# A change to a kernel

A Trainium2 kernel in raw Bass. Each change is traced through the code before it is run; then its result is given, and at the end why.

## The inputs

From the reference program:

~~~python
D_MODEL = 2048
BATCH = 1
SEQ = 256
DEPTH = 1
N_MIXERS = 2
HEAD_DIM = 128
GDN_QK_HEADS = D_MODEL // HEAD_DIM
GDN_V_HEADS = 2 * GDN_QK_HEADS
GDN_CONV = 4
GDN_CHUNK = 64
GDN_DQK = GDN_QK_HEADS * HEAD_DIM
GDN_DV = GDN_V_HEADS * HEAD_DIM
GDN_CONV_CH = 2 * GDN_DQK + GDN_DV
GDN_IN = GDN_CONV_CH + GDN_DV + 2 * GDN_V_HEADS
NSA_Q_HEADS = D_MODEL // HEAD_DIM
NSA_KV_HEADS = NSA_Q_HEADS // 4
NSA_GROUP = NSA_Q_HEADS // NSA_KV_HEADS
N_BRANCH = 3
CMP_LEN = 32
CMP_STRIDE = 16
SLC_LEN = 64
SLC_TOP = 16
WINDOW = 512
NSA_QBLOCK = 64
NSA_DQ = NSA_Q_HEADS * HEAD_DIM
NSA_DKV = NSA_KV_HEADS * HEAD_DIM
NSA_IN = NSA_DQ + 6 * NSA_DKV + NSA_Q_HEADS * N_BRANCH
_FF_RAW = -(-8 * D_MODEL // 3)
D_FF = -(-_FF_RAW // 256) * 256
ROPE_THETA = 10000.0
POS_OFFSET_MAX = 32768
LN_EPS = 1e-5
NORM_EPS = 1e-6
ALPHA_DN = (2 * DEPTH) ** 0.25
BETA_DN = (8 * DEPTH) ** -0.25
CHUNK = 64
CONV_WIDTH = D_MODEL
CONV_K = 3
SSM_WIDTH = D_MODEL // 2
SSM_GROUP = 16
SSM_STATE = 64
def setup_inputs(seed=0):
    out = dict(first_inputs(seed))
    for name, value in second_inputs(seed + 1).items():
        if name != "x":
            out[name + "_2"] = value
    return out
def setup_inputs(seed=0):
    import zlib
    import numpy as np
    out = dict(_drawn_inputs(seed))
    spreads = {}
    factors = {'mod_b': 4.884,
     'ln_b': 3.617,
     'gdn_norm_w': 3.353,
     'norm_g_2': 5.887,
     'a_re_2': 64.0,
     'a_im_2': 64.0,
     'log_dt_2': 64.0,
     'b_re_2': 64.0,
     'b_im_2': 64.0,
     'c_re_2': 64.0,
     'c_im_2': 64.0,
     'b_glu_2': 200.0,
     'final_g_2': 22.039,
     'd_skip_2': 4.817,
     'w_glu_2': 7.005,
     'w_out_b_2': 4.262}
    for name, (base, spread) in spreads.items():
        noise = np.random.default_rng([zlib.crc32(name.encode()), seed]).standard_normal(out[name].shape)
        drawn = base * np.exp(spread * noise) if base else spread * noise
        out[name] = __import__('jax').numpy.asarray(drawn.astype(out[name].dtype))
    for name, factor in factors.items():
        out[name] = (out[name] * factor).astype(out[name].dtype)
    return out
~~~

## The kernel

This version passes the check below. Parts that the changes do not touch are left out, as marked.

~~~python
import math
from contextlib import ExitStack
import concourse.bass as bass
import concourse.mybir as mybir
F32 = mybir.dt.float32
F32R = mybir.dt.float32r
ALU = mybir.AluOpType
ACT = mybir.ActivationFunctionType
P = 128
T = 256
TT = T // P
D = 2048
KD = D // P
NH = 32
NQK = 16
NIT = NQK // 2
VH = 4
GQ, GK, GV, GZ, GB, GA = 0, 2048, 4096, 8192, 12288, 12320
FF = 5632
KF = FF // P
PAIRS = 32
ALPHA = 2.0 ** 0.25
LN_EPS = 1e-5
EPS = 1e-6
LEVELS = (2, 4, 8, 16, 32)
BIG = -1.0e30
V_MODB, V_C, V_FG = 0, 96, 112
V_LNG, V_LNB, V_NG, V_CW2 = 128, 160, 192, 208
V_CW = 256
V_NW, V_BGLU, V_DSK = 512, 513, 521
V_ROWS = (128, 128, 128, 128, 17)
def order(*names):
    return {n: i + 1 for i, n in enumerate(names)}
# ... lines 34 to 40 stand in the diff
LN_QSCALE = -0.5 * math.log(128.0)
N_VEC = 12
NCH = 24
N_GDN = NCH * (NIT + 1)
RING = 3
PAUSE = (1, 4)
CK_FF = 40
CK_FB = CK_FF + 16
CK_FD = CK_FB + 24 * (KF // 4 - 1)
CK_HYB = CK_FD + 8
CK_MIX = CK_HYB + 32
CK_GA = CK_MIX + 128
CK_GLU = CK_GA + 8
CK_TAIL = CK_GLU + 8
CK_LAST = CK_TAIL + 3 * 28
CK_O = CK_LAST + 20
CK_END = CK_O + 32
AHEAD = 3
W_GDN = 128 * (NIT + 1)
def out_chunk(t):
    if t < 8:
        return t // 4, 12 + t % 4, t % 4 == 3
    return 2 + (t - 8) // 16, (t - 8) % 16, (t - 8) % 16 == 15
FIRST = [(g, 2 * c + i) for c in range(4) for g in range(3) for i in range(2)]
def chunk_of(g, n):
    return FIRST[n] if isinstance(g, int) and g == 0 else (n // 8, n % 8)
def gdn_bytes(g, n):
    return sum(32 if chunk_of(g, m)[0] == 0 else 16 for m in range(n % 4, n + 1, 4))
C_V, C_BG, C_CG, C_ZA, C_U, C_ZB, C_GA, C_GB = 0, 2048, 4096, 6144, 8192, 9216, 10240, 12288
MAGIC = 12582912.0
LN2_HI = 0.693359375
LN2_LO = math.log(2.0) - LN2_HI
TURN = (6.28125, 0.0019350051879882812, 2 * math.pi - 6.28125 - 0.0019350051879882812)
AO0 = 2
N_CST = 1 + 4 + 1 + 1 + 7
A0 = {"vec": 2, "cond": 3, "x3": 7, "beta": 8, "sp": 10, "tok": 13}
V0 = {"cw": 1, "gc": 2, "tok": 3}
MOD_SEQ = [c + 4 * i for c in range(4) for i in range(2)]
def build(nc, A, out):
    ctx = ExitStack()
    with ctx:
        def sb(name, shape, dt=F32):
            return ctx.enter_context(nc.sbuf_tensor(name, shape, dt))
        def sem(name):
            return ctx.enter_context(nc.semaphore(name))
        ident = sb("ident", [P, P])
        ones = sb("ones", [P, P])
        mneg = sb("mneg", [P, P])
        m1t = sb("m1t", [P, P])
        masks = sb("masks", [P, 6, P])
        msk = {s: masks[:, i, :] for i, s in enumerate(LEVELS + (64,))}
        vc = sb("vc", [P, 640])
        modt = sb("modt", [P, 96])
        cst = sb("cst", [P, 4])
        sc1p = sb("sc1p", [P, KD])
        condt = sb("condt", [P, KD])
        x_at = nc.sbuf_base
        xT = sb("xT", [P, KD, T])
        h_at = nc.sbuf_base
        sb("hT", [P, KD, T])
        wr_at = nc.sbuf_base
        wr = sb("wr", [P, 10, 1024])
        ARENA = 31900
        arena_at = nc.sbuf_base
        arena = sb("arena", [P, ARENA])
        at = [0]
        def take(*shape):
            n = 1
            for s in shape:
                n *= s
            v = arena[:, at[0]:at[0] + n]
            at[0] += n
            assert at[0] <= ARENA, at
            names = "abcd"[:len(shape)]
            return v.rearrange(f"p ({' '.join(names)}) -> p {' '.join(names)}",
                               **{k: s for k, s in zip(names[:-1], shape[:-1])}) if len(shape) > 1 else v
        oT = take(NH, T)
        xtok = oT[:, 0:16, :].rearrange("p a b -> p (a b)").rearrange("p (t n) -> p t n", t=TT)
        vstage = oT[:, 16:19, :].rearrange("p a b -> p (a b)")[:, 0:640].rearrange("p (t n) -> p t n", t=5)
        mw = [take(4, 512) for _ in range(2)]
        acc = take(2, 512)
        acc2 = mw[0][:, 0:2, :]
        mod_at = [at[0] + 2048 * i for i in range(3)]
# ... lines 124 to 129 left out
        tb_at = at[0]
# ... lines 131 to 134 left out
        db_at = at[0]
        dTb = take(8, P)
        lTb = take(8, P)
        mod_at.append(at[0])
        aTb = take(8, P)
        vtok = take(8, P)
        kg_at = at[0]
# ... lines 142 to 172 left out
        at[0] = 0
# ... lines 174 to 177 left out
        lnb_at = at[0]
# ... lines 179 to 181 left out
        assert at[0] == A1
        at[0] = B2
# ... lines 184 to 195 left out
        small_at = at[0]
# ... lines 197 to 203 left out
        at[0] = -(-at[0] // 8) * 8
        wx_at = at[0]
# ... lines 206 to 213 left out
        at[0] = 0
# ... lines 215 to 217 left out
        ya_at = at[0]
        yaT = take(KD, T)
        assert at[0] <= A1
        at[0] = B1
# ... lines 222 to 225 left out
        cg_at = at[0]
        cgb = take(4, T)
        cvb = take(4, T)
        m_at = at[0]
# ... lines 230 to 234 left out
        gb_at = at[0]
        ucur = [take(T) for _ in range(2)]
        assert at[0] <= small_at and gb_at + 4 * T <= small_at
# ... lines 238 to 244 left out
        at[0] = 0
        glu = take(8, T)
        gat = take(4, T)
        assert at[0] <= ya_at
        at[0] = gb_at
# ... lines 250 to 276 left out
        s_v = sem("s_v")
# ... lines 278 to 479 left out
        def _(pool):
# ... lines 481 to 510 left out
            def row_load(it):
                rows = gate_rows.rearrange("h (c t) -> c h t", c=TT)[:, bass.ds(it * VH, VH), :]
                for c in range(TT):
                    pool.dma_start(rowb[:, c], rows[c].unsqueeze(0).broadcast_to([P, VH, P])).then_inc(s_row, 16)
            def batch(it, o_low=None):
                if o_low:
                    o_low(1)
                for t in range(2):
                    mod_load(it * 8 + 32, t)
                for t in range(1, 22):
                    if o_low and t < 6:
                        o_low(t + 1)
                    low(it + 1, t + 2)
                    if t == 7 and not o_low:
                        pool.wait_ge(s_v, it * len(VO) + VO["dt"])
                        row_load(it + 1)
                    if t == 4:
                        mod_load(it * 8 + 32, 2)
                    if t >= 8 and t % 2 == 0 and t <= 16:
                        mod_load(it * 8 + 32, t // 2 - 1)
                if not o_low:
                    for t in range(RING):
                        low(it + 2, t)
# ... lines 534 to 540 left out
            pool.sem_inc(s_low, 4)
# ... lines 542 to 555 left out
            pool.wait_ge(s_v, NIT * len(VO))
# ... lines 557 to 602 left out
            pool.sem_inc(s_tab, 1)
# ... lines 604 to 617 left out
        def _(pe):
# ... lines 619 to 646 left out
            pe.sem_inc(s_pk, RING)
            pe.sem_inc(s_ck, 4)
# ... lines 649 to 718 left out
            def delta(it):
                bp, bv, ba = it * len(PEO), it * len(VO), it * len(AO)
                def V(name): pe.wait_ge(s_v, bv + VO[name])
                def Ac(name): pe.wait_ge(s_a, ba + AO0 + AO[name])
                pe.wait_ge(s_sq1, it + 1)
                pe.wait_ge(s_v, bv)
# ... lines 725 to 735 left out
                V("qkn")
# ... lines 737 to 749 left out
                V("u2")
# ... lines 751 to 761 left out
                V("at")
# ... lines 763 to 765 left out
                for s in LEVELS:
# ... lines 767 to 830 left out
                pe.wait_ge(s_acc, it * 8 + 40)
# ... lines 832 to 894 left out
            for t in range(CK_FF):
# ... lines 896 to 905 left out
                if t == 4:
                    pe.wait_ge(s_v, NIT * len(VO))
# ... lines 908 to 952 left out
            def down(j, per, c, it):
                pe.wait_ge(s_hg, it + 1)
                for n in range(4):
                    pe.wait_ge(s_dn, it * 4 + (n + 1))
# ... lines 957 to 992 left out
            pe.sem_inc(s_yp, 8)
# ... lines 994 to 1040 left out
        def _(act):
# ... lines 1042 to 1101 left out
            def delta(it):
                bp, bv = it * len(PEO), it * len(VO)
                def PEw(name): act.wait_ge(s_pe, bp + PEO[name])
                def V(name): act.wait_ge(s_v, bv + VO[name])
# ... lines 1106 to 1129 left out
                for s in LEVELS:
# ... lines 1131 to 1174 left out
            def beside(j, taps=True):
                steps = delta(j)
                for t in range(1, 24):
                    if t < 6 and not taps:
# ... lines 1179 to 1181 left out
                    elif taps:
# ... lines 1183 to 1186 left out
                    if t == 8 and taps:
                        tap(j + 1, 0)
                    if t == 16 and taps:
# ... lines 1190 to 1194 left out
            def turn(j, more=None):
# ... lines 1196 to 1200 left out
                act.wait_ge(s_v, j * len(VO) + VO["og"])
# ... lines 1202 to 1226 left out
            act.wait_ge(s_v, NIT * len(VO))
# ... lines 1228 to 1274 left out
            def gates(j, per, c, it):
                used(j, per, c)
                if not isinstance(it, int):
                    act.wait_ge(s_hm, it)
# ... lines 1279 to 1294 left out
            for sem in (s_uz, s_uz, s_za, s_gb):
                act.sem_inc(sem, 1)
# ... lines 1297 to 1359 left out
            act.sem_inc(s_sq, 1)
# ... lines 1361 to 1364 left out
        def _(dve):
# ... lines 1366 to 1398 left out
                m.then_inc(s_h1, 1)
                dve.wait_ge(s_h2, c + 1)
                x4, h4, l4 = (b[:, 4 * c:4 * c + 4, :].rearrange("p a b -> p (a b)") for b in (xT, h_s[0], h_s[1]))
                v.tensor_tensor(l4, x4, h4.bitcast(F32), ALU.subtract).then_inc(s_h3, 1)
            def mod_half(base, t, half):
                if half == 0:
                    dve.wait_ge(s_mw[t % 2], base * 8 + (16 * (t // 2 + 1) - 8 * 32))
                for k in range(2 * half, 2 * half + 2):
                    kk = (t % 4) * 4 + k
                    dst = acc[:, (t // 4) % 2, :]
                    if kk == 0:
                        m = v.tensor_scalar(dst, mw[t % 2][:, k, :], condt[:, kk:kk + 1], None, ALU.mult)
                    else:
                        m = stt(out=dst, in0=mw[t % 2][:, k, :], scalar=condt[:, kk:kk + 1], in1=dst,
                                op0=ALU.mult, op1=ALU.add)
                    if k < 3:
                        link(m)
                if half == 1:
                    m.then_inc(s_acc, 1)
                    dve.wait_ge(s_acc, base + t + 1)
            dve.wait_ge(s_a0, A0["cond"])
            def gate_weights():
                dve.wait_ge(s_wb1, 1)
                v.tensor_tensor(wb[1][:, 0:1024], wba, wb[0][:, 0:1024].bitcast(F32), ALU.subtract)
                v.tensor_tensor(wb[1][:, 1024:NWB], wba[:, 0:96], wb[0][:, 1024:NWB].bitcast(F32), ALU.subtract)\
                    .then_inc(s_wb2, 1)
            for i in range(8):
                if i >= 2:
                    dve.wait_ge(s_p0, 6 + i - 2)
                hook = None
                if i == 1:
                    hook = gate_weights
                elif i and i % 2 == 0:
                    hook = lambda i=i: hidden_first(i // 2 - 1)
                mod_first(i, hook)
            hidden_first(3)
            dve.wait_ge(s_vv, 96)
            restart()
            cwv = vc[:, V_CW:V_CW + 256].rearrange("p (a t) -> p a t", a=4)
            def taps(g):
                link(v.tensor_copy(cwc[:, :, 0:2], cwv[:, :, bass.ds(g * 2, 2)]))
                link(v.tensor_copy(cwc[:, :, 2:4], cwv[:, :, bass.ds(g * 2 + 16, 2)]))
                return v.tensor_copy(cwc[:, :, 4:8], cwv[:, :, bass.ds(g * 4 + 32, 4)])
            taps(0).then_inc(s_v0, 1)
            dve.wait_ge(s_a0, A0["sp"])
            gxv = lambda r: gx[0:NH, r, :]
            link(stt(out=gxv(1), in0=aT[0:NH], scalar=0.0, in1=bT[0:NH], op0=ALU.max, op1=ALU.add))
            link(v.tensor_scalar(gxv(1), gxv(1), alog[0:NH, 2:3], -1.0, ALU.mult, ALU.mult))
            link(v.memset(gxv(0), 1.0))
            for c in range(TT):
                link(v.tensor_tensor_scan(gx[0:NH, 3, c * P:(c + 1) * P], gx[0:NH, 0, c * P:(c + 1) * P],
                                          gx[0:NH, 1, c * P:(c + 1) * P], 0.0, ALU.mult, ALU.add))
            v.tensor_scalar(gx[0:NH, 0, 0:P], gx[0:NH, 3, 0:P], -1.0, gx[0:NH, 3, P - 1:P], ALU.mult, ALU.add)\
                .then_inc(s_v0, 1)
            dve.wait_ge(s_a0, A0["tok"])
            v.tensor_scalar(tk[:, 5, :], tk[:, 4, :], -1.0, None, ALU.mult).then_inc(s_v0, 1)
            def conv(g, grp):
                for sh in range(1, 4):
                    if sh == 1:
                        dve.wait_ge(s_cv, g * 8 + 4 * grp + 4)
                    for n in range(4):
                        tile = grp * 4 + n
                        m = stt(out=pend[:, tile, sh:T], in0=pg[grp][:, n * T:(n + 1) * T - sh],
                                scalar=cwc[:, 3 - sh, tile:tile + 1], in1=pend[:, tile, sh:T],
                                op0=ALU.mult, op1=ALU.add)
                    if sh < 3:
                        link(m)
                    else:
                        m.then_inc(s_cd, 1)
                    yield
            def bc_heads(m):
                return m[:].unsqueeze(1).broadcast_to([P, 8, P])
            def delta(it, mods):
                bp, ba, bv = it * len(PEO), it * len(AO), it * len(VO)
                def PEw(name): dve.wait_ge(s_pe, bp + PEO[name])
                def Ac(name): dve.wait_ge(s_a, ba + AO0 + AO[name])
                def done(m): m.then_inc(s_v, 1)
                restart()
                dve.wait_ge(s_v0, V0["tok"])
                dve.wait_ge(s_qk, it + 1)
# ... lines 1479 to 1488 stand in the diff
                        n = c * VH + h
                        m = stt(out=dTb[:, n, :], in0=rowb[:, c, h], scalar=tkc[:, c, h:h + 1], in1=mneg[:],
                                op0=ALU.subtract, op1=ALU.min)
# ... lines 1492 to 1497 stand in the diff
                for c in range(TT):
                    for h in range(VH):
                        n, b = c * VH + h, c * 2 + h // 2
                        m = stt(out=lTb[:, n, :], in0=pd[0][:, b * P:(b + 1) * P], scalar=tkc[:, 2 + c, h:h + 1],
                                in1=dTb[:, n, :], op0=ALU.mult, op1=ALU.mult)
                done(m)
                dve.wait_ge(s_v, bv + VO["lt"])
                link(v.tensor_tensor(Ub, lTb, bc_heads(m1t), ALU.mult))
                done(v.tensor_tensor(Ub, bc_heads(ident), Ub, ALU.subtract))
                for b in range(4):
                    m = v.tensor_tensor(aTb[:, 2 * b:2 * b + 2, :],
                                        pd[0][:, 512 + b * P:512 + (b + 1) * P].unsqueeze(1).broadcast_to([P, 2, P]),
                                        dTb[:, 2 * b:2 * b + 2, :], ALU.mult)
                done(m)
                yield
                par = 0
                Xf, Tf, Uf = (b.rearrange("p a b -> p (a b)") for b in (Xb, Tb, Ub))
                for s in LEVELS:
                    PEw(f"x{s}")
                    done(v.tensor_tensor(Xb, pd[par][:].rearrange("p (a b) -> p a b", b=P), bc_heads(msk[s]), ALU.mult))
                    par ^= 1
                    yield
                    PEw(f"tx{s}")
                    done(v.tensor_tensor(Tf, Tf, pd[par][:], ALU.subtract))
                    if s == 2:
                        pass
                    par ^= 1
                    par ^= 1
                    yield
                PEw("x64")
                done(v.tensor_tensor(Xb, pd[par][:].rearrange("p (a b) -> p a b", b=P), bc_heads(msk[64]), ALU.mult))
                yield
                PEw("ux64")
                done(v.tensor_tensor(Uf, Uf, pd[0][:], ALU.subtract))
                yield
                PEw("o0")
                done(v.tensor_copy(ob[:, 0:VH, :].rearrange("p a b -> p (a b)"), pd[0][:, 512:1024]))
                yield
                PEw("r")
                for h in range(VH):
                    m = stt(out=rhs1[:, h, :], in0=pd[1][:, h * P:(h + 1) * P], scalar=tkc[:, 5, h:h + 1],
                            in1=vtok[:, VH + h, :], op0=ALU.mult, op1=ALU.add)
                done(m)
                yield
                PEw("o1")
                done(v.tensor_tensor(ob[:, VH:8, :].rearrange("p a b -> p (a b)"),
                                     ob[:, VH:8, :].rearrange("p a b -> p (a b)"), pd[1][:, 0:512], ALU.add))
                Ac("rstd")
                done(v.tensor_tensor(ob, ob, rstd.unsqueeze(2).broadcast_to([P, 8, P]), ALU.mult))
                yield
            def columns(it):
                def PEw(name): dve.wait_ge(s_pe, it * len(PEO) + PEO[name])
                PEw("mod")
                v.tensor_tensor(modt[:, bass.ds(it * 8 + 32, 8)], pd[1][:, 0:8],
                                vc[:, bass.ds(it * 8 + V_MODB + 32, 8)], ALU.add).then_inc(s_v, 1)
            def finish(it):
                def PEw(name): dve.wait_ge(s_pe, it * len(PEO) + PEO[name])
                PEw("otr")
                dve.wait_ge(s_a, it * len(AO) + AO0)
                for c in range(TT):
                    m = stt(out=oT[:, bass.ds(it * VH, VH), c * P:(c + 1) * P],
                            in0=pd[0][:, c * 512:(c + 1) * 512].rearrange("p (h t) -> p h t", h=VH),
                            scalar=vc[:, V_NW:V_NW + 1], in1=zT[:, :, c * P:(c + 1) * P], op0=ALU.mult, op1=ALU.mult)
                m.then_inc(s_v, 1)
            for grp in range(2):
                for _ in conv(0, grp):
                    pass
            def mods(base, t):
                if t == 0:
                    mod_half(base, 0, 0)
                if t < 15:
                    mod_half(base, (t + 1) // 2, (t + 1) % 2)
            with dve.Fori(0, NIT - 1) as j:
                steps = delta(j, True)
                for t in range(17):
                    next(steps, None)
                    if t == 4:
                        first = conv(j + 1, 0)
                    if 4 <= t < 7:
                        next(first)
# ... lines 1578 to 1581 left out
                    mods(j * 8 + 32, t)
# ... lines 1583 to 1596 left out
            dve.sem_inc(s_lc, 4)
# ... lines 1598 to 1601 left out
            for t in range(17):
                next(steps, None)
                mods(NIT * 8 + 24, t)
# ... lines 1605 to 1697 left out
            def powers():
# ... lines 1699 to 1717 left out
                dve.sem_inc(s_vp, 1)
# ... lines 1719 to 1763 left out
            def hidden(j, per, c, it):
                restart()
                used(j, per, c)
                dve.wait_ge(s_sg, it + 1)
                v.tensor_tensor(fl(hgt), fl(sg), pg[1][:], ALU.mult).then_inc(s_hm, 1)
                dve.wait_ge(s_hm, it + 1)
# ... lines 1770 to 1777 left out
            dve.sem_inc(s_dn, 2)
# ... lines 1779 to 1835 left out
            dve.sem_inc(s_h, 2)
            dve.sem_inc(s_yt, 2)
            for sem in (s_bg, s_ya, s_m, s_ms):
                dve.sem_inc(sem, 1)
# ... lines 1840 to 1843 left out
            def taps(j):
                dve.wait_ge(s_tp, j + 1)
                for sh in (1, 2):
                    for n in range(4):
                        m = stt(out=cvb[:, n, sh:T], in0=cgb[:, n, 0:T - sh],
                                scalar=vc[:, bass.ds(j * 4 + (V_CW2 + (2 - sh) * KD + n), 1)], in1=cvb[:, n, sh:T],
                                op0=ALU.mult, op1=ALU.add)
                    link(m)
# ... lines 1852 to 1858 left out
            with dve.Fori(0, 4) as j:
                restart()
                stream(j, 32, CK_MIX, 32, {
                    **{4 * q + 1: (lambda q=q: pair(j, q)) for q in range(8)},
                    15: lambda: out_cg(j), 18: lambda: taps(j), 19: lambda: tile_out(j, 0), 24: lambda: out_bg(j),
# ... lines 1864 to 1932 left out
~~~

## The check

Each version is built for the chip and then run in the instruction-level simulator with its race detector on. The run must end, and the outputs must be finite and agree with the reference within bounds. A version can fail by a data race, a semaphore race, a deadlock, NaN or inf, wrong values, a read of memory that it has not written, or a refusal by the build. The simulator fills memory that was never written with NaN and refuses most reads of bytes that still belong to an earlier tile. The race detector takes semaphore waits and drains, with what follows from them, as order. Queue order serves between TensorE's matmuls and transposes, except in the row-tile case below; on another engine it does not order a compute instruction's write after an earlier compute instruction's read, whatever the distance. It also counts as data races, when nothing orders them, two engines on one PSUM bank and 32-partition quadrant, reads included; two matmuls from different row tiles of one tiling mode into one bank and quadrant; and two Pool instructions in which different Q7 cores both read or both write the same 16 partitions, the cores being counted from each operand's start partition. A wait on an engine's compute instruction covers its earlier compute instructions. Most reads of SBUF or PSUM bytes last written under another tensor's name are refused, padding included.

## Change 1, to the kernel above

~~~diff
--- before.py
+++ after.py
@@ -34,7 +34,7 @@
 PEO = order("ssq", "vtok", "gram", "ktok", "t2", "x2", "tx2", "u2", "x4", "tx4", "u4", "x8",
             "tx8", "u8", "x16", "tx16", "u16", "x32", "tx32", "u32", "x64", "ux64", "v0", "s", "o0", "r",
             "qs", "v1", "o1", "mod", "otr")
-VO = order("scal", "dt", "qkn", "lt", "u2", "at", *[f"{a}{s}" for s in LEVELS for a in ("x", "t")],
+VO = order("dt", "qkn", "scal", "lt", "u2", "at", *[f"{a}{s}" for s in LEVELS for a in ("x", "t")],
            "x64", "u64", "o0", "rhs1", "o1", "on", "modt", "og")
 AO = order("rn", "exp", "vtok", "kg", "t2", *[f"u{s}" for s in LEVELS], "v0", "s", "qs", "v1",
            "rstd", "qkv", "z")
@@ -1479,10 +1479,6 @@
                 fq = qk.rearrange("p a b -> p (a b)")
                 v.tensor_tensor(sqb, fq, fq, ALU.mult).then_inc(s_sq1, 1)
                 link(v.tensor_copy(tkc, tk[:, :, bass.ds(it * VH, VH)]))
-                if mods:
-                    done(taps(it + 1))
-                else:
-                    dve.sem_inc(s_v, 1)
                 dve.wait_ge(s_row, it * 32 + 32)
                 for c in range(TT):
                     for h in range(VH):
@@ -1492,6 +1488,10 @@
                 done(m)
                 Ac("rn")
                 done(v.tensor_tensor(qk.rearrange("p a b -> p (a b)"), qk.rearrange("p a b -> p (a b)"), rnb, ALU.mult))
+                if mods:
+                    done(taps(it + 1))
+                else:
+                    dve.sem_inc(s_v, 1)
                 yield
                 PEw("gram")
                 Ac("exp")
~~~

### Trace

1. Hunk by hunk.
- Hunk 1 reorders `VO`: `scal, dt, qkn` (1, 2, 3) becomes `dt, qkn, scal` (1, 2, 3). `lt` stays 4, and the length stays 6 + 10 + 8 = 24. It touches every named wait on `s_v`.
- Hunk 2 removes the `if mods` block after the `tkc` copy: `done(taps(it + 1))`, which writes `cwc`, or `dve.sem_inc(s_v, 1)`.
- Hunk 3 puts the same block after the `qkn` multiply and before the first `yield`.

2. Do the counts still match the issue order? With `bv = it * 24`, the increments now come from the last `dTb` operation, the `qk` multiply, and then taps or `sem_inc`. The names give 1, 2, 3 in that order, and `lt` is fourth. For it=0 they are 1, 2, 3, 4; for it=3 they are 73, 74, 75, 76; for it=7 they are 169, 170, 171, 172. The totals agree, so `dve.wait_ge(s_v, bv + VO["lt"])` needs the same sum as before.

3. Does `tkc` reach its readers in time? `link(v.tensor_copy(tkc, ...))` stays ahead of the row wait. The body of `link` is left out, but it is the file's device for same-engine dependencies, and the `dTb` operations that use `tkc[:, c, h:h + 1]` still follow it. The removed block carried only its own internal links in the taps branch and no separate wait in the other branch, so this read is still guarded.

4. What happens in the loop trips, where `mods` is true? `taps(it + 1)` issues two linked copies into `cwc`, then a third whose completion gives `scal`. The first link waits on a Vector completion issued after the `qk` multiply, which also covers that multiply and the `dTb` work. For it=0, `s_v` therefore stands at 2 before the third copy can add one. For it=3 it stands at 74, then 75. Each threshold is met by its own producer.

5. Is `cwc` ready for the next conv? `first = conv(j + 1, 0)` is created at t=4, while taps now runs before the first `yield`, at t=0. The wait for `lt` in the next step also covers the third copy. The Scalar engine's tap code and its waits are left out, so whether it waits for `scal` by name, or waits for it before producing `rn`, cannot be decided from the printed lines.

6. Pool waits at `it * len(VO) + VO["dt"]` before `row_load(it + 1)` overwrites `rowb`. For it=0 the threshold falls from 2 to 1, and the first increment is now the last `dTb` operation itself. Its completion covers the other `rowb` reads, so that guard holds in loop trips.

7. What happens on the final call, where `mods` is false? The call line is left out, but the else branch exists for it, and it matches the tail after `Fori(0, NIT - 1)`. With it=7, bv=168. The sequence is now:
`done(v.tensor_tensor(qk..., rnb, ALU.mult))`
`dve.sem_inc(s_v, 1)`
No link, wait or drain separates them. The multiply increments on completion. `sem_inc` is a bare semaphore operation. The Trainium skill's PSUM page says that a sequencer-only instruction waits only for earlier instructions to be dispatched, not completed, so such an increment is no completion signal. This increment can therefore land while the `qk` multiply is still running.

8. Who sees that? PE `delta` runs `V("qkn")`, which is `s_v >= 170`. Take 169 from the completed `dTb` work; the bare increment then makes 170 with the multiply unfinished. PE passes and can go on to the products built from `qk`, whose values are still being written. The same threshold can also be met by the multiply, so two increments that nothing orders can satisfy one wait.

9. Was the old placement exposed in the same way? There `sem_inc` followed the linked `tkc` copy, and the previous `s_v` producers were already complete. It made 169 before the `dTb` operation was issued, so 170 and 171 belonged to completions in order. Moving it past two operations in flight creates the ambiguity. The following `PEw("gram")` does not close it, because `gram` is what PE produces after this wait.

10. Other effects: shapes, operands and space are unchanged, and the final sum reaches 192 either way, so the printed waits on `NIT * len(VO)` are still reachable. No printed line shows a deadlock.

11. Ranking: the certain fault is the unordered increment against PE's wait for 170 in the last head group. Early reading of `qk` by PE is its consequence, a data race behind the same wait. The forecast is that the detector stops on a semaphore race.

Verdict before the run: it fails with a semaphore race (chance of passing: 10 in 100).

### Result

The version failed with a semaphore race.

~~~text
SemaphoreRace: DVE (I-18479) increments semaphore 130:s_v from 170 to 171 and is not ordered after Activation (I-16291)'s wait for it >= 169, which can be met by DVE (I-18476) (incremented it to 169) and also by this update: on hardware the wait may pass after either.
~~~

## Trying a fix

Step 7 found the bare `dve.sem_inc(s_v, 1)`. The message's waiter is Activation, not step 8's PE: 169 is 168 + `VO["dt"]`, the increment makes 171. It must follow completion of the `dTb` and `qk` work, so the `else` branch needs a wait for `qkn`, 170.

~~~diff
--- before.py
+++ after.py
@@ -1492,4 +1492,5 @@
                     done(taps(it + 1))
                 else:
+                    dve.wait_ge(s_v, bv + VO["qkn"])
                     dve.sem_inc(s_v, 1)
                 yield
~~~

The wait for 170 needs both the last `dTb` operation and the `qk` multiply, so the bare increment comes after the increments counted by waits for 169 and 170. Nothing else in this call raises `s_v` before it, and neither producer depends on it, so no deadlock follows. The total stays 192. The remaining risk is the left-out Scalar tap code, which may rely on the old place of `scal`; the failing run reached the last head group without reporting it. Chance of passing: 88 in 100.

The patched version passed the check.

The run confirms that the single wait in the `else` branch closes the fault; the patched version was not run on a chip. It cures the fault: the increment now follows both completions that the waits for 169 and 170 count. It keeps the new order of `VO` and gives up only Vector's freedom to run past the multiply on the last call. The printed lines show no other place to mend.

## Why change 1 failed

The deciding rule is that of a wait for at least a count: an increment that the wait did not count, but by which it can also be met, must be ordered after the wait or after the increments that it counted. The moved `sem_inc` was ordered after neither. In the kernel before the change it stood before any `dTb` operation and made the first count itself.

By the Trainium skill's PSUM page, a chip could let Activation or PE through early; harm is possible there, not run.

The trace in hindsight. The forecast was right. Step 7 decided it: a bare increment behind two operations whose completion Vector does not await before it.

Step 11 names a real exposure in "The certain fault is the unordered increment against PE's wait for 170", but not the one reported, which is Activation's wait for 169. Step 8 passed it by with "Take 169 from the completed `dTb` work", an assumption: that completion was not awaited either. PE's wait for 170 is exposed by the same increment, and the patched version closes both.

Step 5 left open whether the hidden Activation code depends on `scal`. The patched version keeps the new order, and the check finds no fault there. Steps 3 and 4 rested on the left-out body of `link`. Step 1 is wrong in "It touches every named wait on `s_v`": only the counts of `scal`, `dt` and `qkn` change, and `lt` and every later name keep theirs.

To carry over. When a bare `sem_inc` that stands in for a compute completion is moved behind operations incrementing the same semaphore, check that it is ordered after their completions, for example by a wait for their count, or else after every wait that counts them. Test every lower threshold it could meet early, starting with the oldest unawaited completion.
